# A change to a kernel

A Trainium2 kernel in Tile for eight cores. Each change is traced through the code before it is run; then its result is given, and at the end why.

## The inputs

From the reference program:

~~~python
D_MODEL = 2048
BATCH = 1
SEQ = 1024
DEPTH = 1
D_MIX = D_MODEL
RWKV_W = D_MIX // 2
HGRN_W = D_MIX - RWKV_W
RWKV_HEAD = 64
RWKV_HEADS = RWKV_W // RWKV_HEAD
HGRN_EXPAND = 128
HGRN_HEADS = HGRN_W // HGRN_EXPAND
HGRN_DV = HGRN_W // HGRN_HEADS
DECAY_LORA = 96
A_LORA = 96
CHUNK = 64
NORM_EPS = 1e-6
LNX_EPS = 64e-5
N_RWKV_COLS = 4 * RWKV_W + DECAY_LORA + A_LORA
N_HGRN_COLS = 4 * HGRN_W
N_IN = N_RWKV_COLS + N_HGRN_COLS
kernel_name = "hymba_rwkv7_hgrn2_layer"
_first_inputs = setup_float32
_narrow_inputs = setup_float32
_drawn_inputs = setup_float32
def setup_float32(seed: int = 0) -> dict:
    key = jax.random.key(0)
    ks = jax.random.split(key, 20)
    f32 = jnp.float32
    nrm = lambda k, s, sc: (jax.random.normal(k, s, f32) * sc)
    return {
        "x": nrm(ks[0], (BATCH, SEQ, D_MODEL), 1.0),
        "norm_g": 1.0 + nrm(ks[1], (DEPTH, D_MODEL), 0.02),
        "w_in": nrm(ks[2], (DEPTH, D_MODEL, N_IN), D_MODEL ** -0.5),
        "mu": jax.random.uniform(ks[3], (DEPTH, N_RWKV_COLS), f32, 0.0, 1.0),
        "w0": jax.random.uniform(ks[4], (DEPTH, RWKV_W), f32, -4.0, 0.0),
        "w2": nrm(ks[5], (DEPTH, DECAY_LORA, RWKV_W), 0.1),
        "a0": nrm(ks[6], (DEPTH, RWKV_W), 0.1),
        "a2": nrm(ks[7], (DEPTH, A_LORA, RWKV_W), 0.1),
        "k_k": 0.85 + nrm(ks[8], (DEPTH, RWKV_W), 0.02),
        "k_a": 1.0 + nrm(ks[9], (DEPTH, RWKV_W), 0.02),
        "r_k": nrm(ks[10], (DEPTH, RWKV_HEADS, RWKV_HEAD), 0.1),
        "lnx_w": 1.0 + nrm(ks[11], (DEPTH, RWKV_W), 0.02),
        "lnx_b": nrm(ks[12], (DEPTH, RWKV_W), 0.01),
        "hgrn_norm_g": 1.0 + nrm(ks[13], (DEPTH, HGRN_W), 0.02),
        "lb_param": nrm(ks[14], (DEPTH + 1, HGRN_W), 0.1),
        "w_out": nrm(ks[15], (DEPTH, D_MIX, D_MODEL), D_MIX ** -0.5),
        "final_g": 1.0 + nrm(ks[16], (D_MODEL,), 0.02),
    }
def setup_float32(seed=0):
    import zlib
    import numpy as np
    out = dict(_first_inputs(seed))
    spreads = {}
    factors = {'a0': 4.554,
     'k_k': 8.0,
     'k_a': 8.0,
     'lnx_w': 8.0,
     'lnx_b': 8.0,
     'hgrn_norm_g': 7.459,
     'final_g': 2.899}
    for name, (base, spread) in spreads.items():
        noise = np.random.default_rng([zlib.crc32(name.encode()), seed]).standard_normal(out[name].shape)
        drawn = base * np.exp(spread * noise) if base else spread * noise
        out[name] = __import__('jax').numpy.asarray(drawn.astype(out[name].dtype))
    for name, factor in factors.items():
        out[name] = (out[name] * factor).astype(out[name].dtype)
    return out
def setup_float32(seed=0):
    out = dict(_narrow_inputs(seed))
    wider = {'k_k': 11.39,
     'k_a': 3.76,
     'lnx_w': 5.09,
     'lnx_b': 10.34,
     'hgrn_norm_g': 4.25,
     'final_g': 3.26}
    for name, times in wider.items():
        mean = out[name].mean()
        out[name] = (mean + times * (out[name] - mean)).astype(out[name].dtype)
    return out
def setup_float32(seed=0):
    import zlib
    import numpy as np
    out = dict(_drawn_inputs(seed))
    spreads = {}
    factors = {}
    for name, (base, spread) in spreads.items():
        noise = np.random.default_rng([zlib.crc32(name.encode()), seed]).standard_normal(out[name].shape)
        drawn = base * np.exp(spread * noise) if base else spread * noise
        out[name] = __import__('jax').numpy.asarray(drawn.astype(out[name].dtype))
    for name, factor in factors.items():
        out[name] = (out[name] * factor).astype(out[name].dtype)
    return out
def setup_inputs():
    return {k: jnp.asarray(v).astype(jnp.bfloat16) for k, v in setup_float32(0).items()}
~~~

## The kernel

This version passes the check below. Parts that the changes do not touch are left out, as marked.

~~~python
from contextlib import ExitStack
from concourse import mybir
import concourse.bass as bass
from concourse.libnrt import (
    PhysicalAddress,
    get_dma_mask_from_physical,
    logical_to_physical_core_id,
)
from concourse.kernels.custom_comms.mesh import (
    tile_mesh_allgather_device,
    tile_mesh_alltoall_device,
)
F32 = mybir.dt.float32
BF = mybir.dt.bfloat16
AF = mybir.ActivationFunctionType
OP = mybir.AluOpType
RG = [list(range(8))]
ALL = ("core_a", "core_b", "hbm")
RK_COLS = 4096 + 192
NORM_EPS = 1e-6
LNX_EPS = 64e-5
C_W = 0.6065306597126334
def input_shard_spec():
    return {
        "w0": (None, ALL),
        "w2": (None, None, ALL),
        "a0": (None, ALL),
        "a2": (None, None, ALL),
        "k_k": (None, ALL),
        "k_a": (None, ALL),
        "r_k": (None, ALL, None),
        "lnx_w": (None, ALL),
        "lnx_b": (None, ALL),
        "hgrn_norm_g": (None, ALL),
        "lb_param": (None, ALL),
        "w_out": (None, None, ALL),
        "final_g": (ALL,),
    }
def kernel(tc, ins, outs):
    nc = tc.nc
    V, A, G, T, S = nc.vector, nc.scalar, nc.gpsimd, nc.tensor, nc.sync
    pid = nc.partition_id()
    x, w_in, out = ins["x"], ins["w_in"], outs[0]
    NS = mybir.DependencyInfo(mybir.DependencyClass.NoSync, mybir.DependencyReason.SCHED_ONLY)
    SY = mybir.DependencyInfo(mybir.DependencyClass.Sync, mybir.DependencyReason.DATA)
    with ExitStack() as es:
        cp = es.enter_context(tc.sbuf_pool(name="const", bufs=1))
        pp = es.enter_context(tc.psum_pool(name="psum", bufs=1))
        def C(shape, dt, name):
            return cp.tile(shape, dt, name=name)
        def H(shape, dt, name, bufs=1, tag=None):
            return hp.tile(shape, dt, name=name, tag=tag or name, bufs=bufs)
        def P(shape, dt, name, tag):
            return pp.tile(shape, dt, name=name, tag=tag, bufs=2)
        yr0 = C([128, 8192], BF, "yr0")
        wo = C([128, 16, 256], BF, "wo")
        xres = C([128, 8, 256], BF, "xres")
        fg = C([128, 256], BF, "fg")
        def flat(t):
            return t[:].rearrange("p a b -> p (a b)")
        xs = yr0[:, 0:2048]
        for g in range(2):
            S.dma_start(out=xs[32 * g : 32 * g + 32, :], in_=x[0, bass.ds(pid * 32 + 256 * g, 32), :])
        A.dma_start(out=xs[64:128, :], in_=x[0, bass.ds(pid * 64 + 512, 64), :])
        A.preload_act_table_set("exp_and_others")
        xe = C([48, 128], BF, "xe")
        for e, row in enumerate(((pid * 32 + 1023) % 1024, pid * 32 + 255, pid * 64 + 511)):
            G.dma_start(out=xe[16 * e : 16 * e + 16, :], in_=x[0, bass.ds(row, 1), :].rearrange("o (k p) -> (o k) p", p=128))
        ngr = C([18, 128], BF, "ngr")
        V.memset(ngr[:], 0.0)
        A.dma_start(out=ngr[0:16, :], in_=ins["norm_g"][0, :].rearrange("(k p) -> k p", p=128))
        A.dma_start(out=ngr[16:18, 0:96], in_=ins["mu"][0, 4096:4288].rearrange("(j c) -> j c", c=96))
        ws = [C([128, 16, 128], BF, f"ws{j}") for j in range(8)]
        w_v = w_in[0].rearrange("(k p) c -> p k c", p=128)
        def load_w(j):
            base = j * 1024 if j < 4 else RK_COLS + (j - 4) * 1024
            return S.dma_start(out=ws[j][:], in_=w_v[:, :, bass.ds(pid * 128 + base, 128)])
        wl = flat(wo).rearrange("p (k c) -> p k c", k=16)
        S.dma_start(out=wl, in_=w_in[0, :, 4096:4352].rearrange("(k p) c -> p k c", p=128))
        load_w(1)
        prow = C([32, 128], BF, "prow")
        V.memset(prow[:], 0.0)
        mu = ins["mu"][0, :]
        A.dma_start(out=prow[0:4, :], in_=mu[0:4096].rearrange("(j c) -> j c", c=1024)[:, bass.ds(pid * 128, 128)])
        ploads = [(prow[i : i + 1, :], ins[n][:, :]) for i, n in ((6, "w0"), (7, "a0"), (8, "k_k"), (9, "k_a"), (11, "lnx_w"), (12, "lnx_b"), (13, "hgrn_norm_g"))]
        ploads.append((prow[10:11, :], ins["r_k"].rearrange("a b c -> a (b c)")))
        ploads.append((prow[14:16, :], ins["lb_param"][:, :]))
        w2s = C([96, 128], BF, "w2s")
        a2s = C([96, 128], BF, "a2s")
        ploads += [(w2s[:], ins["w2"][0]), (a2s[:], ins["a2"][0])]
        def sel(ap, pattern, base, cm, op=OP.is_ge, fill=0.0):
            return G.affine_select(ap, ap, pattern, op, fill, base=base, channel_multiplier=cm)
        def grp(ap, g, lo, hi):
            ng = 128 // g
            n = ap.shape[1] // ng
            sel(ap, [[-g, ng], [0, n]], -lo, 1)
            return sel(ap, [[g, ng], [0, n]], hi - 1, -1)
        ident = C([128, 128], BF, "ident")
        G.memset(ident[:], 0.0)
        sel(ident[:], [[-1, 128]], 0, 1, OP.not_equal, 1.0)
        identb = ident[:].unsqueeze(1)
        for d_, s_ in ploads[0:6]:
            G.dma_start(out=d_, in_=s_)
        on128 = C([128, 128], BF, "on128")
        V.memset(on128[:], 1.0 / 128)
        later = C([128, 8], F32, "later")
        V.memset(later[:], 1.0)
        V.memset(later[:, 0:1], 0.0)
        nhalf = C([128, 1], F32, "nhalf")
        V.memset(nhalf[:], -0.5)
        cb = C([128, 4], F32, "cb")
        for i_, v_ in enumerate((5.545177444479562, LNX_EPS, NORM_EPS, 40.0)):
            V.memset(cb[:, i_ : i_ + 1], v_)
        sq = yr0[:, 2048:4096]
        ssq = C([128, 3], F32, "ssq")
        sq_i = A.activation(sq[:, 0:1024], xs[:, 0:1024], AF.Square, accum_out=ssq[:, 0:1])
        for d_, s_ in ploads[6:]:
            S.dma_start(out=d_, in_=s_)
        V.scalar_tensor_tensor(sq[:, 1024:2048], xs[:, 1024:2048], 1.0, xs[:, 1024:2048], OP.mult, OP.mult, accum_out=ssq[:, 2:3])
        V.tensor_tensor(ssq[:, 1:2], ssq[:, 0:1], ssq[:, 2:3], OP.add)
        V.tensor_scalar(ssq[:, 1:2], ssq[:, 1:2], 1.0 / 2048, NORM_EPS, OP.mult, OP.add)
        rs0 = C([128, 1], F32, "rs0")
        G.tensor_tensor(rs0[:], ssq[:, 1:2], nhalf[:, 0:1], OP.pow)
        par = C([128, 34], F32, "par")
        ppg = P([128, 18], BF, "ppg", "rg")
        T.transpose(ppg[:], ngr[:], ident[0:18, 0:18])
        V.tensor_copy(par[:, 16:34], ppg[:])
        V.tensor_scalar(sq, xs, rs0[:, 0:1], None, OP.mult)
        pxe = P([128, 48], BF, "pxe", "proj")
        T.transpose(pxe[:], xe[:], ident[0:48, 0:48])
        xet = C([128, 3, 16], BF, "xet")
        V.tensor_copy(xet[:], pxe[:].rearrange("p (e k) -> p e k", e=3))
        sqe = C([128, 48], BF, "sqe")
        V.tensor_tensor(sqe[:], xet[:].rearrange("p e k -> p (e k)"), xet[:].rearrange("p e k -> p (e k)"), OP.mult)
        pse = P([128, 48], F32, "pse", "proj")
        T.matmul(pse[:], lhsT=on128[:], rhs=sqe[:], start=True, stop=True)
        rse = C([128, 3], F32, "rse")
        V.reduce_sum(rse[:], pse[:].rearrange("p (e k) -> p e k", e=3), axis=mybir.AxisListType.X)
        V.tensor_scalar(rse[:], rse[:], 1.0 / 16, NORM_EPS, OP.mult, OP.add)
        G.tensor_tensor(rse[:], rse[:], nhalf[:].to_broadcast([128, 3]), OP.pow)
        V.tensor_tensor(rse[:, 0:1], rse[:, 0:1], later[:, bass.ds(pid, 1)], OP.mult)
        V.tensor_tensor(xet[:], xet[:], rse[:].unsqueeze(2).to_broadcast([128, 3, 16]), OP.mult)
        hne = C([128, 3, 16], BF, "hne")
        V.tensor_tensor(hne[:], xet[:], par[:, 16:32].unsqueeze(1).to_broadcast([128, 3, 16]), OP.mult)
        hn = flat(xres)
        hn0 = hn[:, 0:1024].rearrange("p (g k j) -> p g k j", g=2, k=16)
        hn1 = hn[:, 1024:2048].rearrange("p (k j) -> p k j", k=16)
        pts = []
        for kq in range(4):
            pt = P([128, 4, 128], BF, "pt", "inv" if kq % 2 else "hg")
            pts.append(pt)
            for k in range(4):
                T.transpose(pt[:, k, :], sq[:, 128 * (4 * kq + k) : 128 * (4 * kq + k) + 128], ident[:])
            ng = par[:, 16 + 4 * kq : 20 + 4 * kq]
            if kq == 1:
                for k in range(4):
                    A.activation(
                        hn0[:, :, 4 + k, :], pt[:, k, 0:64].rearrange("p (g j) -> p g j", g=2), AF.Copy, scale=ng[:, k : k + 1],
                    )
                continue
            hn_i = V.tensor_tensor(
                hn0[:, :, 4 * kq : 4 * kq + 4, :].rearrange("p g k j -> p k g j"),
                pt[:, :, 0:64].rearrange("p k (g j) -> p k g j", g=2),
                ng.unsqueeze(2).unsqueeze(3).to_broadcast([128, 4, 2, 32]), OP.mult,
            )
        for kq in range(4):
            i_ = V.tensor_tensor(
                hn1[:, 4 * kq : 4 * kq + 4, :], pts[kq][:, :, 64:128],
                par[:, 16 + 4 * kq : 20 + 4 * kq].unsqueeze(2).to_broadcast([128, 4, 64]), OP.mult,
            )
            tc.add_manual_dep(i_.ins, hn_i.ins.name, NS, reason="the first half goes first")
            hn1_i = i_
        hna_t = [cp.tile([128, 8256], BF, name=f"hna{h}") for h in range(2)]
        hna0 = hna_t[0][:, 0:8192].rearrange("p (g r k j) -> p g r k j", g=2, r=8, k=16)
        hna1 = hna_t[1][:, 0:8192].rearrange("p (r k j) -> p r k j", r=8, k=16)
        def gather(dst, src, stream):
            tile_mesh_allgather_device(tc, dst, src, "R P F -> S P R F", replica_groups=RG, stream=stream)
        for g in range(2):
            gather(hna0[:, g].rearrange("p r k j -> p r (k j)"), hn0[:, g].rearrange("p k j -> p (k j)"), g)
        ld = load_w(0)
        tc.add_manual_dep(ld.ins, hn1_i.ins.name, SY, reason="the gathers go first")
        lor = C([96, 2, 131], BF, "lor")
        V.memset(lor[:], 0.0)
        for ty in range(2):
            pl = P([128, 131], F32, "pl", "rg")
            for o, r in (
                (pl[0:96, 0:66].rearrange("p (g j) -> p g j", g=2)[:, :, 1:33], lambda k: hn0[:, :, k, :]),
                (pl[0:96, 67:131], lambda k: hn1[:, k, :]),
                (pl[0:96, 0:99].rearrange("p (e j) -> p e j", e=3)[:, :, 0], lambda k: hne[:, :, k]),
            ):
                for k in range(16):
                    T.matmul(o, lhsT=wl[:, k, 96 * ty : 96 * ty + 96], rhs=r(k), start=k == 0, stop=k == 15)
            lraw = C([96, 131], BF, f"lraw{ty}")
            A.activation(lraw[:], pl[0:96, :], AF.Copy)
            d = lor[:, ty, 1:131]
            V.tensor_tensor(d, lraw[:, 0:130], lraw[:, 1:131], OP.subtract)
            lor_i = V.scalar_tensor_tensor(d, d, par[0:96, 32 + ty : 33 + ty], lraw[:, 1:131], OP.mult, OP.add)
            if ty == 0:
                A.activation(d, d, AF.Tanh)
        lora = yr0[0:96, 4096:6192].rearrange("p (r a t) -> p r a t", r=8, a=2)
        gather(lora.rearrange("p r a t -> p r (a t)"), lor[:].rearrange("p a t -> p (a t)"), 2)
        def full(name, v, dt=BF):
            t = C([128, 128], dt, name)
            i_ = G.memset(t[:], v)
            tc.add_manual_dep(i_.ins, lor_i.ins.name, SY, reason="the gathers go first")
            return t
        bd1 = full("bd1", 1.0)
        sel(bd1[:], [[-64, 2], [0, 64]], 0, 1)
        sel(bd1[:], [[64, 2], [0, 64]], 63, -1)
        m_lt = full("m_lt", 1.0)
        sel(m_lt[:], [[1, 128]], -1, -1)
        m_tt1 = full("m_tt1", 0.0)
        G.memset(m_tt1[:].rearrange("p (g j) -> p g j", j=2)[:, :, 1], 1.0)
        grp(m_tt1[:], 2, 0, 1)
        sel(m_tt1[:], [[-1, 128]], 0, 1, OP.not_equal, 1.0)
        LEVELS = (2, 4, 8, 16, 32, 64)
        m_p, p1b = {}, {}
        for m in LEVELS:
            m_p[m] = C([128, 64], BF, f"m_p{m}")
            i_ = G.memset(m_p[m][:], 1.0)
            tc.add_manual_dep(i_.ins, lor_i.ins.name, SY, reason="the gathers go first")
            grp(m_p[m][:], 2 * m, m, 2 * m)
            sel(m_p[m][:], [[-2 * m, 64 // m], [-1, m]], 0, 1, OP.not_equal, 1.0)
            p1b[m] = C([128, 8, 128], BF, f"p1_{m}")
            i_ = V.tensor_copy(p1b[m][:], identb.to_broadcast([128, 8, 128]))
            tc.add_manual_dep(i_.ins, hn_i.ins.name, NS, reason="the norm goes first")
        bd64 = C([128, 128], BF, "bd64")
        V.tensor_scalar(bd64[:], bd1[:], 1.0 / 64, None, OP.mult)
        cen = C([128, 128], BF, "cen")
        V.tensor_tensor(cen[:], ident[:], bd64[:], OP.subtract)
        zer = C([128, 128], BF, "zer")
        V.memset(zer[:], 0.0)
# ... lines 233 to 242 left out
        for j in (2, 5, 6, 4, 3, 7):
            ld = load_w(j)
            tc.add_manual_dep(ld.ins, lor_i.ins.name, SY, reason="the gathers go first")
        hn1_go = G.tensor_copy(hn1[0:1, 0, 0:1], hn1[0:1, 0, 0:1])
        tc.add_manual_dep(hn1_go.ins, ld.ins.name, SY, reason="the sections go first")
        gather(hna1.rearrange("p r k j -> p r (k j)"), hn1.rearrange("p k j -> p (k j)"), 3)
        scr = C([1, 1], BF, "scr")
        hn1_in = G.tensor_copy(scr[:], hna_t[1][0:1, 0:1])
        m_h = {}
        for m in (8, 4):
            m_h[m] = C([128, 128], BF, f"m_h{m}")
            ms = G.memset(m_h[m][:], 0.0)
            if m == 8:
                tc.add_manual_dep(ms.ins, lor_i.ins.name, SY, reason="the gathers go first")
            else:
                tc.add_manual_dep(ms.ins, mask_i.ins.name, NS, reason="in order")
            G.memset(m_h[m][:].rearrange("p (g j) -> p g j", j=2 * m)[:, :, m : 2 * m], 1.0)
            mask_i = grp(m_h[m][:], 2 * m, 0, m)
        m_d4 = C([128, 128], BF, "m_d4")
        ms = G.memset(m_d4[:], 1.0)
        tc.add_manual_dep(ms.ins, mask_i.ins.name, NS, reason="in order")
        grp(m_d4[:], 4, 0, 4)
        sel(m_d4[:], [[1, 128]], 0, -1)
        ppar = P([128, 32], BF, "ppar", "rg")
        ppar_i = T.transpose(ppar[:], prow[:], ident[0:32, 0:32])
        V.tensor_copy(par[:, 0:16], ppar[:, 0:16])
        der = C([128, 16], F32, "der")
        V.tensor_scalar(der[:, 0:4], par[:, 0:4], -1.0, 1.0, OP.mult, OP.add)
        V.tensor_scalar(der[:, 4:6], par[:, 6:8], 0.5, None, OP.mult)
        V.tensor_scalar(der[:, 6:7], par[:, 9:10], 0.5, None, OP.mult)
        V.tensor_scalar(der[:, 7:8], par[:, 9:10], -0.5, 1.0, OP.mult, OP.add)
        V.tensor_tensor(der[:, 11:12], par[:, 14:15], par[:, 15:16], OP.subtract)
        phase_a = []
        phase_a.append(A.activation(der[:, 12:13], der[:, 11:12], AF.Tanh, scale=0.5))
        V.tensor_scalar(der[:, 13:14], der[:, 12:13], -0.5, 0.5, OP.mult, OP.add)
        V.tensor_scalar(der[:, 14:15], der[:, 12:13], 0.5, 0.5 + 2.4e-7, OP.mult, OP.add)
        def pc(i):
            return par[:, i : i + 1]
        def dc(i):
            return der[:, i : i + 1]
        lw_h = [C([128, 4, 129], F32, f"lw{h}") for h in range(2)]
        ta_h = [C([128, 512], BF, f"ta{h}") for h in range(2)]
        lw_aff = []
        for h in range(2):
            pw = P([128, 512], F32, "pw", "hg")
            pa = P([128, 512], F32, "pa", "hg")
            for ps, w_, ty in ((pw, w2s, 0), (pa, a2s, 1)):
                for g in range(2 - h):
                    lo, n_ = (67, 64) if h else (1 + 33 * g, 32)
                    T.matmul(ps[:, 256 * g : 256 * g + 8 * n_], lhsT=w_[:], rhs=lora[:, :, ty, lo : lo + n_], start=True, stop=True)
            V.memset(lw_h[h][:, :, 0:1], 0.0)
            lwv = lw_h[h][:, :, 1:129]
            phase_a.append(A.activation(lwv, pw[:].rearrange("p (b t) -> p b t", b=4), AF.Tanh, scale=0.5, bias=dc(4)))
            lw_aff.append(V.tensor_scalar(lwv, lwv, 0.5, 0.5, OP.mult, OP.add))
            phase_a.append(A.activation(ta_h[h][:], pa[:], AF.Tanh, scale=0.5, bias=dc(5)))
        pre6 = A.preload_act_table_set("natural_log_exp_and_others")
        for a_ in phase_a:
            tc.add_manual_dep(pre6.ins, a_.ins.name, NS, reason="act table order")
        exps = []
        def act(*a, **k):
            i_ = A.activation(*a, **k)
            if a[2] in (AF.Exp, AF.Ln):
                exps.append(i_)
                tc.add_manual_dep(i_.ins, pre6.ins.name, NS, reason="act table order")
            return i_
        hp = es.enter_context(tc.sbuf_pool(name="half", bufs=1, reuse_waits="tile"))
        late = [
            (wo[:], ins["w_out"][0].rearrange("(k p) c -> p k c", p=128)),
            (xres[:], x[0].rearrange("(n t) d -> t n d", t=128)[:, :, bass.ds(pid * 256, 256)]),
            (fg[:], ins["final_g"][:].unsqueeze(0).to_broadcast([128, 256])),
        ]
        for d_, s_ in late:
            ld = S.dma_start(out=d_, in_=s_)
            tc.add_manual_dep(ld.ins, hn1_in.ins.name, SY, reason="the gathers go first")
# ... lines 317 to 323 left out
        def v4(ap):
            return ap.rearrange("p (b t) -> p b t", b=4)
        def proj(h, j):
            ps = P([128, 512], F32, "proj", "proj")
            if h == 0 and j == 1:
                for g in range(2):
                    for k in range(16):
                        mm_i = T.matmul(
                            ps[:, 256 * g : 256 * g + 256], lhsT=ws[j][:, k, :], rhs=hna0[:, g, :, k, :], start=k == 0, stop=k == 15
                        )
                    if g == 0:
                        tc.add_manual_dep(ppar_i.ins, mm_i.ins.name, NS, reason="the projection goes first")
                return ps
            for k in range(16):
                rhs = hna1[:, :, k, :] if h else hna0[:, :, :, k, :].rearrange("p g r j -> p (g r) j")
                T.matmul(ps[:], lhsT=ws[j][:, k, :], rhs=rhs, start=k == 0, stop=k == 15)
            return ps
        def mixed(h, j):
            ps = proj(h, j)
            mp = H([128, 513], BF, "mp", 2)
            first = h == 0
            if h == 0:
                V.memset(mp[:, 0:1], 0.0)
            else:
                V.tensor_copy(mp[:, 0:1], carry[:, j : j + 1])
            cp_i = act(mp[:, 1:513], ps[:], AF.Copy, scale=pc(j))
            if first and j != 1:
                tc.add_manual_dep(cp_i.ins, phase_a[-1].ins.name, NS, reason="lora first")
            if h == 0:
                cy_i = V.tensor_copy(carry[:, j : j + 1], mp[:, 512:513])
            o = H([128, 512], BF, f"mx{j}")
            st_i = V.scalar_tensor_tensor(o[:], ps[:], dc(j), mp[:, 0:512], OP.mult, OP.add)
            return o
        def sigm(o, z):
            e_ = H([128, 512], F32, "sg", 2)
            zc = H([128, 512], BF, "tmp", 2)
            V.tensor_scalar(zc[:], z[:], -40.0, None, OP.max)
            act(e_[:], zc[:], AF.Exp, scale=-1.0)
            act(e_[:], e_[:], AF.Ln, bias=1.0)
            act(o[:], e_[:], AF.Exp, scale=-1.0)
        def tokmajor(src, dst, tag):
            pt = P([128, 4, 128], BF, "ptk", tag)
            for b in range(4):
                T.transpose(pt[:, b, :], src[:, 128 * b : 128 * b + 128], ident[:])
            act(dst, pt[:], AF.Copy)
        def rwkv(h):
            R = {}
            lw, ta = lw_h[h], ta_h[h]
            gc = H([128, 4, 129], F32, "gc")
            V.tensor_tensor_scan(
                gc[:].rearrange("p b t -> p (b t)"), scm1[:].rearrange("p b t -> p (b t)"),
                lw[:].rearrange("p b t -> p (b t)"), 0.0, OP.mult, OP.add,
            )
            wr = H([128, 3, 4], F32, "wr", 2)
            act(wr[:, 0, :], gc[:, :, 64], AF.Exp, scale=-C_W)
            gd = lw
            V.tensor_tensor(gd[:], gc[:], gc[:, :, 64:65].to_broadcast([128, 4, 129]), OP.subtract)
            act(wr[:, 1, :], gd[:, :, 128], AF.Exp, scale=-C_W)
            V.tensor_tensor(wr[:, 2, 0:3], wr[:, 1, 0:3], wr[:, 0, 1:4], OP.mult)
# ... lines 383 to 390 left out
            kkr = H([128, 512], BF, "kkr")
            V.tensor_scalar(kkr[:], kx[:], pc(8), None, OP.mult)
            ksq = H([128, 512], BF, "tmp", 2)
            V.tensor_tensor(ksq[:], kkr[:], kkr[:], OP.mult)
            pn = P([128, 512], F32, "pn", "rg")
            T.matmul(pn[:], lhsT=bd1[:], rhs=ksq[:], start=True, stop=True)
            nn = H([128, 512], F32, "fr")
# ... lines 398 to 406 left out
            aneg = H([128, 512], BF, "tmp", 2)
            V.tensor_scalar(aneg[:], ta[:], -0.5, -0.5, OP.mult, OP.add)
            V.tensor_tensor(bet[:], kkn[:], aneg[:], OP.mult)
            V.tensor_tensor(bet[:], bet[:], e_n[:], OP.mult)
            k2 = H([128, 512], BF, "k2")
            V.tensor_scalar(k2[:], ta[:], dc(6), dc(7), OP.mult, OP.add)
            V.tensor_tensor(k2[:], k2[:], kx[:], OP.mult)
            kh = H([128, 512], BF, "kh")
# ... lines 415 to 418 left out
            rk = H([128, 512], BF, "rk")
            V.tensor_scalar(rk[:], rx[:], pc(10), None, OP.mult)
            V.tensor_tensor(rk[:], rk[:], k2[:], OP.mult)
            def amat(l, r, hd, dst, pool):
                ps = P([128, 4, 128], F32, "pam", "rg")
                for b in range(4):
                    T.matmul(
# ... lines 426 to 430 left out
                if pool:
                    act(dst, ps[:], AF.Copy)
                    G.affine_select(dst, dst, [[0, 4], [1, 128]], OP.is_ge, 0.0, base=0, channel_multiplier=-1)
                else:
                    V.tensor_tensor(dst, ps[:], m_lt[:].unsqueeze(1).to_broadcast([128, 4, 128]), OP.mult)
            lt = H([128, 8, 128], BF, "lt")
            tm = H([128, 8, 128], BF, "tm")
# ... lines 438 to 441 left out
            def hs(t, hd):
                return t[:, 4 * hd : 4 * hd + 4, :]
            for hd in range(2):
                amat(bet, alp, hd, hs(lt, hd), False)
            V.tensor_tensor(lt[:], lt[:], identb.to_broadcast([128, 8, 128]), OP.add)
            V.tensor_tensor(tt[:], lt[:], m_tt1[:].unsqueeze(1).to_broadcast([128, 8, 128]), OP.mult)
            ptm = P([128, 8, 128], BF, "ptm", "inv")
            for i in range(8):
                T.transpose(ptm[:, i, :], tt[:, i, :], ident[:])
            act(tm[:], ptm[:], AF.Copy)
            for m in LEVELS:
                def hc(ap, q):
                    if len(ap.shape) == 3:
                        return ap.rearrange("p i (g q m) -> p i g q m", q=2, m=m)[:, :, :, q, :]
                    return ap.rearrange("p (g q m) -> p g q m", q=2, m=m)[:, :, q, :]
                def pgm(ap):
                    return ap.rearrange("p i (g m) -> p i g m", m=m)
                p1 = p1b[m]
                pq = P([128, 8, 64], F32, "pq", "inv")
                for i in range(8):
                    T.matmul(pq[:, i, :], lhsT=lt[:, i, :], rhs=hc(tm[:, i, :], 0), start=True, stop=True)
                V.tensor_tensor(
                    hc(p1[:], 0), pgm(pq[:]),
                    m_p[m][:].rearrange("p (g m) -> p g m", m=m).unsqueeze(1).to_broadcast([128, 8, 64 // m, m]), OP.mult,
                )
                if m < 64:
                    pt2 = P([128, 8, 64], F32, "pt2", "inv")
                    for i in range(8):
                        T.matmul(pt2[:, i, :], lhsT=tt[:, i, :], rhs=hc(p1[:, i, :], 0), start=True, stop=True)
                pqt = P([128, 8, 64], F32, "pqt", "inv")
                for i in range(8):
                    T.matmul(pqt[:, i, :], lhsT=p1[:, i, :], rhs=hc(tt[:, i, :], 1), start=True, stop=True)
                if m < 64:
                    act(hc(tm[:], 0), pgm(pt2[:]), AF.Copy)
                act(hc(tt[:], 1), pgm(pqt[:]), AF.Copy)
            vx = mixed(h, 2)
            xa = H([128, 4, 2, 128], BF, "xa")
            tokmajor(alp, xa[:, :, 1, :], "rg")
            bt_t = H([128, 4, 128], BF, "bt_t")
            tokmajor(bet, bt_t[:], "rg")
            kh_t = H([128, 4, 128], BF, "kh_t")
            tokmajor(kh, kh_t[:], "rg")
            vx_t = H([128, 4, 128], BF, "vx_t")
            tokmajor(vx, vx_t[:], "rg")
            for hd in range(2):
                amat(kh, alp, hd, hs(ak, hd), False)
                amat(bet, rh, hd, hs(rb, hd), True)
                amat(kh, rh, hd, hs(rkm, hd), True)
            pbn = P([128, 512], F32, "pbn", "rg")
            T.matmul(pbn[:], lhsT=bd1[:], rhs=rk[:], start=True, stop=True)
            bon = H([128, 512], BF, "bon", 1, "kkr")
            V.tensor_tensor(bon[:], pbn[:], vx[:], OP.mult)
            px = P([128, 4, 128], F32, "px", "rg")
            for b in range(4):
                for hd in range(2):
                    sl = slice(64 * hd, 64 * hd + 64)
                    T.matmul(px[:, b, sl], lhsT=ak[:, 4 * hd + b, :], rhs=vx_t[:, b, sl], start=True, stop=True)
            act(xa[:, :, 0, :], px[:], AF.Copy)
            ua = H([128, 4, 2, 128], BF, "ua", 1, "tm")
            for bb in range(2):
                pu = P([128, 2, 2, 128], F32, "pu", "inv")
                for b2 in range(2):
                    for hd in range(2):
                        b, sl = 2 * bb + b2, slice(64 * hd, 64 * hd + 64)
                        T.matmul(pu[:, b2, :, sl], lhsT=tt[:, 4 * hd + b, :], rhs=xa[:, b, :, sl], start=True, stop=True)
                act(ua[:, 2 * bb : 2 * bb + 2], pu[:], AF.Copy)
            pm = P([128, 4, 128], F32, "pm", "inv")
            pnn = P([128, 4, 128], F32, "pnn", "inv")
            for b in range(4):
                T.matmul(pm[:, b, :], lhsT=ua[:, b, 1, :], rhs=bt_t[:, b, :], start=True, stop=True)
# ... lines 512 to 514 left out
            for hd in range(2):
                sl = slice(64 * hd, 64 * hd + 64)
                V.tensor_tensor(mbd[sl, :, sl], pm[sl, :, sl], ident[sl, sl].unsqueeze(1).to_broadcast([64, 4, 64]), OP.add)
                V.tensor_tensor(nbd[sl, :, sl], pnn[sl, :, sl], wr[sl, 2, :].unsqueeze(2).to_broadcast([64, 4, 64]), OP.mult)
            pr = P([128, 4, 128], F32, "pr", "rg")
            for b in range(4):
                for hd in range(2):
                    sl = slice(64 * hd, 64 * hd + 64)
                    T.matmul(pr[sl, b, :], lhsT=ua[:, b, 1, sl], rhs=rb[:, 4 * hd + b, :], start=True, stop=True)
            rt = H([128, 4, 128], BF, "rt", 1, "e_c")
            V.tensor_tensor(rt[:], pr[:], v4(rh[:]), OP.add)
            py = P([128, 4, 128], F32, "py", "rg")
            for b in range(4):
                for hd in range(2):
                    sl = slice(64 * hd, 64 * hd + 64)
                    T.matmul(py[sl, b, :], lhsT=ua[:, b, 0, sl], rhs=rb[:, 4 * hd + b, :], start=b == 0, stop=False, skip_group_check=True)
                    T.matmul(py[sl, b, :], lhsT=vx_t[:, b, sl], rhs=rkm[:, 4 * hd + b, :], start=False, stop=False, skip_group_check=True)
            st = state["r"]
            if h == 1:
                st0_ = H([128, 128], BF, "st", 6)
                V.tensor_scalar(st0_[:], st[:], wr[:, 0, 0:1], None, OP.mult)
                st = st0_
            for b in range(4):
                if not (h == 1 and b == 3):
                    pst = P([128, 128], F32, "pst", "inv")
                    T.matmul(pst[:], lhsT=mbd[:, b, :], rhs=st[:], start=True, stop=True)
                    stn = H([128, 128], BF, "st", 6)
                    V.scalar_tensor_tensor(stn[:], pst[:], wr[:, 2, b : b + 1], nbd[:, b, :], OP.mult, OP.add)
                T.matmul(py[:, b, :], lhsT=st[:], rhs=rt[:, b, :], start=False, stop=b == 3, skip_group_check=True)
                st = stn
            state["r"] = st
            yb = H([128, 512], BF, "yb", 2, "tmp")
            act(yb[:], py[:].rearrange("p b t -> p (b t)"), AF.Copy)
            pc_ = P([128, 512], F32, "pc_", "rg")
            T.matmul(pc_[:], lhsT=cen[:], rhs=yb[:], start=True, stop=True)
            ysq = H([128, 512], BF, "tmp", 2)
            act(ysq[:], pc_[:], AF.Square)
            pv = P([128, 512], F32, "pv", "rg")
            T.matmul(pv[:], lhsT=bd64[:], rhs=ysq[:], start=True, stop=True)
            rv = H([128, 512], F32, "fr")
# ... lines 555 to 557 left out
            V.tensor_tensor(yn[:], pc_[:], rv[:], OP.mult)
            V.tensor_scalar(yn[:], yn[:], pc(11), pc(12), OP.mult, OP.add)
            V.tensor_tensor(yn[:], yn[:], bon[:], OP.add)
            R["yn"] = yn
            return R
        def gate_r(h):
            gx = mixed(h, 3)
            gs = H([128, 512], BF, "gs", 1, "e_n")
            sigm(gs, gx)
            return gx, gs
        def gate_h(h):
            pg = proj(h, 7)
            hg = H([128, 512], BF, "hgt", 1, "hq")
            act(hg[:], pg[:], AF.Copy)
            gh = H([128, 512], BF, "gh", 1, "e_p")
            sigm(gh, hg)
            return hg, gh
        def fill(am, mask, ps):
            V.copy_predicated(am[:], mask[:].bitcast(mybir.dt.uint16).unsqueeze(1).to_broadcast([128, 4, 128]), ps[:])
# ... lines 577 to 622 left out
                def sp(t, q):
                    return t[:].rearrange("p (g q m) -> p g q m", q=2, m=m)[:, :, q, :]
# ... lines 625 to 683 left out
        for ty in range(2):
            yrt[0, ty, 0] = yr0[:, 4096 * ty : 4096 * ty + 4096].rearrange("p (r t) -> p r t", r=8)
        for (ty, u), j in (((0, 0), 1), ((0, 1), 0), ((1, 0), 2), ((1, 1), 5)):
            yrt[1, ty, u] = flat(ws[j]).rearrange("p (r t) -> p r t", r=8)
        def exchange(h, ty, y, g):
            V.tensor_tensor(y[:], y[:], g[0][:], OP.mult)
            V.tensor_tensor(ysb[h][ty][:], y[:], g[1][:], OP.mult)
            if h == 0:
                gather(yrt[0, ty, 0], ysb[h][ty][:], ty)
            else:
                for u in range(2):
                    gather(yrt[1, ty, u], ysb[h][ty][:, 256 * u : 256 * u + 256], 4 + 2 * ty + u)
        oas = {}
        last = {}
        def after(eng, i_):
            if eng in last:
                tc.add_manual_dep(i_.ins, last[eng].ins.name, NS, reason="order of the output stage")
            last[eng] = i_
        def part(n, ps, ty, opens=True):
            for k in range(8 * ty, 8 * ty + 8):
                if n < 4:
                    l_ = yrt[0, ty, 0][:, k % 8, 128 * n : 128 * n + 128]
                else:
                    l_ = yrt[1, ty, (n - 4) // 2][:, k % 8, 128 * (n % 2) : 128 * (n % 2) + 128]
                i_ = T.matmul(ps, lhsT=l_, rhs=wo[:, k, :], start=opens and k == 0, stop=k == 15, skip_group_check=True)
        opp = {}
        def first_type(n):
            opp[n] = P([128, 256], F32, "oproj", "proj" if n < 6 else "inv")
            part(n, opp[n], 0)
# ... lines 713 to 748 left out
        def stats(n):
            sr = srs[n] = H([128, 2], F32, "sr", 4)
            after("v", V.reduce_sum(sr[:, 0:1], oas[n][:, :, 256:258].bitcast(F32).rearrange("p r o -> p (r o)"), axis=mybir.AxisListType.X))
            after("a", act(sr[:, 1:2], sr[:, 0:1], AF.Ln, scale=1.0 / 2048, bias=cb[:, 2:3]))
            after("a", act(sr[:, 1:2], sr[:, 1:2], AF.Exp, scale=-0.5))
        def write(n):
            ov = oas[n][:, :, 0:256]
            after("v", V.tensor_scalar(ov, ov, srs[n][:, 1:2], None, OP.mult))
            return S.dma_start(out=out[0, 128 * n : 128 * n + 128, :].rearrange("t (r c) -> t r c", r=8), in_=ov)
# ... lines 758 to 796 left out
        for n in range(4, 8):
            outproj(n)
            if n in (4, 7):
                tc.add_manual_dep(late.pop(0).ins, last["a"].ins.name, SY, reason="the pieces go first")
# ... lines 801 to 805 left out
~~~

## The check

Each version is built for the chip and then run in the instruction-level simulator with its race detector on. The run must end, and the outputs must be finite and agree with the reference within bounds. A version can fail by a data race, a semaphore race, a deadlock, NaN or inf, wrong values, a read of memory that it has not written, or a refusal by the build. The simulator fills memory that was never written with NaN and refuses most reads of bytes that still belong to an earlier tile. Tile gives a tile its slot at its first write; tiles of one tag take their slots in the order in which the code first writes them, while other ready work may be reordered; a deadlock over slots is found when the kernel is built.

## Change 1, to the kernel above

~~~diff
--- before.py
+++ after.py
@@ -59,25 +59,25 @@
         def flat(t):
             return t[:].rearrange("p a b -> p (a b)")
         xs = yr0[:, 0:2048]
-        for g in range(2):
-            S.dma_start(out=xs[32 * g : 32 * g + 32, :], in_=x[0, bass.ds(pid * 32 + 256 * g, 32), :])
-        A.dma_start(out=xs[64:128, :], in_=x[0, bass.ds(pid * 64 + 512, 64), :])
-        A.preload_act_table_set("exp_and_others")
-        xe = C([48, 128], BF, "xe")
-        for e, row in enumerate(((pid * 32 + 1023) % 1024, pid * 32 + 255, pid * 64 + 511)):
-            G.dma_start(out=xe[16 * e : 16 * e + 16, :], in_=x[0, bass.ds(row, 1), :].rearrange("o (k p) -> (o k) p", p=128))
-        ngr = C([18, 128], BF, "ngr")
-        V.memset(ngr[:], 0.0)
-        A.dma_start(out=ngr[0:16, :], in_=ins["norm_g"][0, :].rearrange("(k p) -> k p", p=128))
-        A.dma_start(out=ngr[16:18, 0:96], in_=ins["mu"][0, 4096:4288].rearrange("(j c) -> j c", c=96))
+        for c in range(2):
+            cs = slice(1024 * c, 1024 * c + 1024)
+            for g in range(2):
+                S.dma_start(out=xs[32 * g : 32 * g + 32, cs], in_=x[0, bass.ds(pid * 32 + 256 * g, 32), cs])
+            A.dma_start(out=xs[64:128, cs], in_=x[0, bass.ds(pid * 64 + 512, 64), cs])
+        ngr = C([16, 128], BF, "ngr")
+        A.dma_start(out=ngr[:], in_=ins["norm_g"][0, :].rearrange("(k p) -> k p", p=128))
+        mlr = C([2, 128], BF, "mlr")
+        V.memset(mlr[:], 0.0)
+        A.dma_start(out=mlr[:, 0:96], in_=ins["mu"][0, 4096:4288].rearrange("(j c) -> j c", c=96))
         ws = [C([128, 16, 128], BF, f"ws{j}") for j in range(8)]
         w_v = w_in[0].rearrange("(k p) c -> p k c", p=128)
-        def load_w(j):
+        def load_w(j, eng=S):
             base = j * 1024 if j < 4 else RK_COLS + (j - 4) * 1024
-            return S.dma_start(out=ws[j][:], in_=w_v[:, :, bass.ds(pid * 128 + base, 128)])
+            return eng.dma_start(out=ws[j][:], in_=w_v[:, :, bass.ds(pid * 128 + base, 128)])
         wl = flat(wo).rearrange("p (k c) -> p k c", k=16)
-        S.dma_start(out=wl, in_=w_in[0, :, 4096:4352].rearrange("(k p) c -> p k c", p=128))
-        load_w(1)
+        A.dma_start(out=wl, in_=w_in[0, :, 4096:4352].rearrange("(k p) c -> p k c", p=128))
+        load_w(1, A)
+        A.preload_act_table_set("exp_and_others")
         prow = C([32, 128], BF, "prow")
         V.memset(prow[:], 0.0)
         mu = ins["mu"][0, :]
@@ -103,54 +103,41 @@
             G.dma_start(out=d_, in_=s_)
         on128 = C([128, 128], BF, "on128")
         V.memset(on128[:], 1.0 / 128)
-        later = C([128, 8], F32, "later")
-        V.memset(later[:], 1.0)
-        V.memset(later[:, 0:1], 0.0)
         nhalf = C([128, 1], F32, "nhalf")
         V.memset(nhalf[:], -0.5)
         cb = C([128, 4], F32, "cb")
         for i_, v_ in enumerate((5.545177444479562, LNX_EPS, NORM_EPS, 40.0)):
             V.memset(cb[:, i_ : i_ + 1], v_)
         sq = yr0[:, 2048:4096]
-        ssq = C([128, 3], F32, "ssq")
-        sq_i = A.activation(sq[:, 0:1024], xs[:, 0:1024], AF.Square, accum_out=ssq[:, 0:1])
+        ssq = C([128, 5], F32, "ssq")
+        for c in range(2):
+            lo = 1024 * c
+            A.activation(sq[:, lo : lo + 544], xs[:, lo : lo + 544], AF.Square, accum_out=ssq[:, 2 * c : 2 * c + 1])
+            V.scalar_tensor_tensor(
+                sq[:, lo + 544 : lo + 1024], xs[:, lo + 544 : lo + 1024], 1.0, xs[:, lo + 544 : lo + 1024],
+                OP.mult, OP.mult, accum_out=ssq[:, 2 * c + 1 : 2 * c + 2],
+            )
         for d_, s_ in ploads[6:]:
             S.dma_start(out=d_, in_=s_)
-        V.scalar_tensor_tensor(sq[:, 1024:2048], xs[:, 1024:2048], 1.0, xs[:, 1024:2048], OP.mult, OP.mult, accum_out=ssq[:, 2:3])
-        V.tensor_tensor(ssq[:, 1:2], ssq[:, 0:1], ssq[:, 2:3], OP.add)
-        V.tensor_scalar(ssq[:, 1:2], ssq[:, 1:2], 1.0 / 2048, NORM_EPS, OP.mult, OP.add)
+        V.reduce_sum(ssq[:, 4:5], ssq[:, 0:4], axis=mybir.AxisListType.X)
+        V.tensor_scalar(ssq[:, 4:5], ssq[:, 4:5], 1.0 / 2048, NORM_EPS, OP.mult, OP.add)
         rs0 = C([128, 1], F32, "rs0")
-        G.tensor_tensor(rs0[:], ssq[:, 1:2], nhalf[:, 0:1], OP.pow)
+        G.tensor_tensor(rs0[:], ssq[:, 4:5], nhalf[:, 0:1], OP.pow)
         par = C([128, 34], F32, "par")
-        ppg = P([128, 18], BF, "ppg", "rg")
-        T.transpose(ppg[:], ngr[:], ident[0:18, 0:18])
-        V.tensor_copy(par[:, 16:34], ppg[:])
-        V.tensor_scalar(sq, xs, rs0[:, 0:1], None, OP.mult)
-        pxe = P([128, 48], BF, "pxe", "proj")
-        T.transpose(pxe[:], xe[:], ident[0:48, 0:48])
-        xet = C([128, 3, 16], BF, "xet")
-        V.tensor_copy(xet[:], pxe[:].rearrange("p (e k) -> p e k", e=3))
-        sqe = C([128, 48], BF, "sqe")
-        V.tensor_tensor(sqe[:], xet[:].rearrange("p e k -> p (e k)"), xet[:].rearrange("p e k -> p (e k)"), OP.mult)
-        pse = P([128, 48], F32, "pse", "proj")
-        T.matmul(pse[:], lhsT=on128[:], rhs=sqe[:], start=True, stop=True)
-        rse = C([128, 3], F32, "rse")
-        V.reduce_sum(rse[:], pse[:].rearrange("p (e k) -> p e k", e=3), axis=mybir.AxisListType.X)
-        V.tensor_scalar(rse[:], rse[:], 1.0 / 16, NORM_EPS, OP.mult, OP.add)
-        G.tensor_tensor(rse[:], rse[:], nhalf[:].to_broadcast([128, 3]), OP.pow)
-        V.tensor_tensor(rse[:, 0:1], rse[:, 0:1], later[:, bass.ds(pid, 1)], OP.mult)
-        V.tensor_tensor(xet[:], xet[:], rse[:].unsqueeze(2).to_broadcast([128, 3, 16]), OP.mult)
-        hne = C([128, 3, 16], BF, "hne")
-        V.tensor_tensor(hne[:], xet[:], par[:, 16:32].unsqueeze(1).to_broadcast([128, 3, 16]), OP.mult)
+        ppg = P([128, 16], BF, "ppg", "rg")
+        T.transpose(ppg[:], ngr[:], ident[0:16, 0:16])
+        V.tensor_copy(par[:, 16:32], ppg[:])
+        drs = C([128, 128], BF, "drs")
+        V.tensor_scalar(drs[:], ident[:], rs0[:, 0:1], None, OP.mult)
         hn = flat(xres)
         hn0 = hn[:, 0:1024].rearrange("p (g k j) -> p g k j", g=2, k=16)
         hn1 = hn[:, 1024:2048].rearrange("p (k j) -> p k j", k=16)
         pts = []
         for kq in range(4):
-            pt = P([128, 4, 128], BF, "pt", "inv" if kq % 2 else "hg")
+            pt = P([128, 4, 128], F32, "pt", "inv" if kq % 2 else "hg")
             pts.append(pt)
             for k in range(4):
-                T.transpose(pt[:, k, :], sq[:, 128 * (4 * kq + k) : 128 * (4 * kq + k) + 128], ident[:])
+                T.matmul(pt[:, k, :], lhsT=xs[:, 128 * (4 * kq + k) : 128 * (4 * kq + k) + 128], rhs=drs[:], start=True, stop=True)
             ng = par[:, 16 + 4 * kq : 20 + 4 * kq]
             if kq == 1:
                 for k in range(4):
@@ -179,24 +166,35 @@
             gather(hna0[:, g].rearrange("p r k j -> p r (k j)"), hn0[:, g].rearrange("p k j -> p (k j)"), g)
         ld = load_w(0)
         tc.add_manual_dep(ld.ins, hn1_i.ins.name, SY, reason="the gathers go first")
+        pml = P([128, 2], BF, "pml", "proj")
+        T.transpose(pml[:], mlr[:], ident[0:2, 0:2])
+        V.tensor_copy(par[:, 32:34], pml[:])
         lor = C([96, 2, 131], BF, "lor")
-        V.memset(lor[:], 0.0)
+        lraw = C([96, 2, 131], BF, "lraw")
+        lmx = C([96, 2, 131], BF, "lmx")
+        V.memset(lraw[:], 0.0)
         for ty in range(2):
-            pl = P([128, 131], F32, "pl", "rg")
+            pl = P([128, 128], F32, "pl", "rg")
             for o, r in (
-                (pl[0:96, 0:66].rearrange("p (g j) -> p g j", g=2)[:, :, 1:33], lambda k: hn0[:, :, k, :]),
-                (pl[0:96, 67:131], lambda k: hn1[:, k, :]),
-                (pl[0:96, 0:99].rearrange("p (e j) -> p e j", e=3)[:, :, 0], lambda k: hne[:, :, k]),
+                (pl[0:96, 0:64].rearrange("p (g j) -> p g j", g=2), lambda k: hn0[:, :, k, :]),
+                (pl[0:96, 64:128], lambda k: hn1[:, k, :]),
             ):
                 for k in range(16):
                     T.matmul(o, lhsT=wl[:, k, 96 * ty : 96 * ty + 96], rhs=r(k), start=k == 0, stop=k == 15)
-            lraw = C([96, 131], BF, f"lraw{ty}")
-            A.activation(lraw[:], pl[0:96, :], AF.Copy)
-            d = lor[:, ty, 1:131]
-            V.tensor_tensor(d, lraw[:, 0:130], lraw[:, 1:131], OP.subtract)
-            lor_i = V.scalar_tensor_tensor(d, d, par[0:96, 32 + ty : 33 + ty], lraw[:, 1:131], OP.mult, OP.add)
+            mul = par[0:96, 32 + ty : 33 + ty]
+            w = lraw[:, ty, :]
+            A.activation(w[:, 0:66].rearrange("p (g j) -> p g j", g=2)[:, :, 1:33], pl[0:96, 0:64].rearrange("p (g j) -> p g j", g=2), AF.Copy)
+            V.tensor_copy(w[:, 67:131], pl[0:96, 64:128])
+            V.tensor_scalar(lor[:, ty, 0:34:33], w[:, 32:66:33], mul, None, OP.mult)
+            V.tensor_scalar(lor[:, ty, 66:67], w[:, 130:131], mul, None, OP.mult)
+            d = lmx[:, ty, :] if ty == 0 else lor[:, ty, :]
+            for lo, hi in ((1, 33), (34, 66), (67, 131)) if ty else ((1, 131),):
+                V.tensor_tensor(d[:, lo:hi], w[:, lo - 1 : hi - 1], w[:, lo:hi], OP.subtract)
+                lor_i = V.scalar_tensor_tensor(d[:, lo:hi], d[:, lo:hi], mul, w[:, lo:hi], OP.mult, OP.add)
             if ty == 0:
-                A.activation(d, d, AF.Tanh)
+                V.tensor_copy(lor[:, 0, 1:68:33], d[:, 1:68:33])
+                A.activation(lor[:, 0, 2:66].rearrange("p (g j) -> p g j", g=2)[:, :, 0:31], d[:, 2:66].rearrange("p (g j) -> p g j", g=2)[:, :, 0:31], AF.Tanh)
+                A.activation(lor[:, 0, 68:131], d[:, 68:131], AF.Tanh)
         lora = yr0[0:96, 4096:6192].rearrange("p (r a t) -> p r a t", r=8, a=2)
         gather(lora.rearrange("p r a t -> p r (a t)"), lor[:].rearrange("p a t -> p (a t)"), 2)
         def full(name, v, dt=BF):
@@ -280,6 +278,13 @@
             return par[:, i : i + 1]
         def dc(i):
             return der[:, i : i + 1]
+        def firsts(r0, r1, a0, a1, e0, e1):
+            return lora[:, r0:r1, a0:a1, 1 + 33 * e0 : 2 + 33 * (e1 - 1) : 33]
+        def lasts(r0, r1, e0, e1):
+            return lora[:, r0:r1, :, 33 * e0 : 1 + 33 * (e1 - 1) : 33]
+        V.tensor_tensor(firsts(1, 8, 0, 2, 0, 3), firsts(1, 8, 0, 2, 0, 3), lasts(0, 7, 0, 3), OP.add)
+        V.tensor_tensor(firsts(0, 1, 0, 2, 1, 3), firsts(0, 1, 0, 2, 1, 3), lasts(7, 8, 0, 2), OP.add)
+        A.activation(firsts(0, 8, 0, 1, 0, 3), firsts(0, 8, 0, 1, 0, 3), AF.Tanh)
         lw_h = [C([128, 4, 129], F32, f"lw{h}") for h in range(2)]
         ta_h = [C([128, 512], BF, f"ta{h}") for h in range(2)]
         lw_aff = []
~~~

### Trace

1. The diff, hunk by hunk.
 - Loads: `xs` comes in two column halves of 1024. `xe` is dropped. `ngr` shrinks to [16,128], a new `mlr` [2,128] holds the two mu rows, and `load_w` gains `eng=S`. `wl` and `ws[1]` move to the ACT queue, with the table preload after them.
 - Norm: `later` is dropped, `ssq` grows to [128,5], and each half is split at 544 between ACT and DVE. The edge-token blocks (`pxe`, `pse`, `rse`, `hne`) go. `drs` is new, and `pt` becomes F32 filled by matmuls (tags "hg", "inv").
 - LoRA: `pml` (tag "proj") is new. `lraw` and `lmx` [96,2,131] are new, the memset moves from `lor` to `lraw`, and `pl` narrows to 128 columns. `lor` is now filled piecewise.
 - After the gather: `firsts`, `lasts`, two adds and a Tanh work on `lora`.

2. Are all bytes of `xs` written before use? For c=0 `cs` is 0:1024 and for c=1 it is 1024:2048. Rows 0:32 and 32:64 arrive on SP and rows 64:128 on ACT, so six DMAs cover 128 x 2048. Squares read 0:544, 544:1024, 1024:1568 and 1568:2048, each inside one half. Tile tracks these dependencies, so the loads are awaited.

3. `ssq`: ACT accumulates into columns 0 and 2, DVE into 1 and 3. `V.reduce_sum(ssq[:, 4:5], ssq[:, 0:4], ...)` then reads four written columns and writes the fifth. `rs0` reads column 4. The sum covers all 2048 features, as the division by 2048 requires.

4. Is the matmul form of the transpose right? The output is `lhsT.T @ rhs`, with `lhsT` being [token, feature] and `drs` the diagonal of `rs0`. So `pt[feature, k, token]` is x times that token's scale. `pt` in F32 is 4*128*4 = 2048 bytes, exactly the one bank that the Trainium skill's PSUM page allows per matmul output. Each k opens with `start=True`, which clears status bits over the bank but not data, and nothing accumulates over k. The finished columns survive. The scale is rounded to bf16 in `drs`, while the scaled data are not rounded until `hn`; the total rounding stays of the same size.

5. `par` columns: `ppg` fills 16:32 from `ngr`, all of whose 16 rows the DMA writes. `pml` fills 32:34 from `mlr`, which is memset and then gets columns 0:96. `pml` is bf16 with 2 elements per partition, one whole 4-byte word, so the paired write of a 2-byte transpose fits. Its reader `mul` follows in program order.

6. `pl`: the first group writes 0:64 as two runs of 32, the second writes 64:128. Both groups end before the other starts in queue order, so the second `start` disturbs only bits. ACT reads 0:64 and DVE reads 64:128 of one bank. Could that be a collision? Tile serializes two engines on the same bank, so the reads are kept apart.

7. `lraw`: the memset covers [96,2,131]. ACT writes `w[:, 0:66]` grouped as 2 x 33, positions 1..32, hence columns 1..32 and 34..65. DVE writes 67..130. Columns 0, 33 and 66 remain zero. The layout therefore has three runs: 1..32, 34..65 and 67..130, with boundaries at 0, 33 and 66.

8. Which columns of `lor` are written for ty=1? `lor[:, 1, 0:34:33]` gives 0 and 33, from `w` columns 32 and 65. `66:67` takes `w[130]`. The loop writes 1..32, 34..65 and 67..130 into `d`, which is `lor[:, 1, :]`. That is all 131 columns. Columns 1, 34 and 67 lack the previous token's share, because the left neighbour in `w` is zero; the later add is meant to supply it.

9. Which columns of `lor` are written for ty=0? Here `d` is `lmx[:, 0, :]`, so the loop writes `lmx` 1..130 and nothing of `lor`. The writes to `lor` are:
 - `tensor_scalar`: 0 and 33, then 66.
 - `lor[:, 0, 1:68:33]`: 1, 34, 67.
 - `lor[:, 0, 68:131]`: 68..130.
 - the grouped Tanh, `lor[:, 0, 2:66].rearrange("p (g j) -> p g j", g=2)[:, :, 0:31]`.

10. Does the grouped Tanh cover 2..32 and 35..65? The slice 2:66 has 64 columns, and g=2 makes j=32. Group 0 spans 2..33 and group 1 spans 34..65. Taking 0:31 gives 2..32 and 34..64. The period of the layout is 33 while this view's period is 32, so the second run is one column early.

11. The union for ty=0 is 0..64 without a gap, then 66..130. Column 65 of `lor[:, 0, :]`, on 96 partitions, has no writer. Column 34, copied raw, is overwritten by Tanh of an incomplete mix. Does another line write column 65? The old `V.memset(lor[:], 0.0)` has become `V.memset(lraw[:], 0.0)`, a different tile. `lor` is a constant-pool tile with bufs=1 and its own name, and the printed code has no further write to it. The question stays open in favour of a fault.

12. Who reads it? `gather(lora..., lor[:].rearrange("p a t -> p (a t)"), 2)` sends all 262 columns, column 65 among them. The read happens on every core, on any schedule, since no write is merely late; there is none. What it would fetch is the simulator's NaN fill. It would land in `lora[:, r, 0, 65]` for all r, and the `pw` matmul for h=0, g=1 reads `lora[:, :, 0, 34:66]`, then Tanh makes `lw`.

13. Remaining places, briefly. `firsts(1,8,0,2,0,3)` names columns 1, 34, 67 of ranks 1..7, and `lasts(0,7,0,3)` names 0, 33, 66 of ranks 0..6: a token's predecessor is the previous rank's last, consistent. For rank 0 the columns 34 and 67 take `lasts(7,8,0,2)`, columns 0 and 33 of rank 7, also consistent, and token 0 gets no share. Outputs are in place with identical patterns, all start at partition 0, and have three free dims. With column 34 already passed through Tanh, the last activation applies it a second time there, a finite wrong value that comes later than the gather.

14. Removed names include `later`, `xe`, `pxe`, `xet`, `sqe`, `pse`, `rse`, `hne`, `sq_i`. No printed surviving line uses them; the left-out lines (233 to 242 among them) cannot be checked. The moved ACT-queue loads have only tracked readers (`wl` in the LoRA matmuls, `ws[1]` in `proj`).

15. Weighing. The certain fault is the unwritten column 65 of `lor[:, 0, :]`, read whole by the third gather. The wrong value in column 34 is also certain but needs a finished run to show. NaN further on is the consequence of the same read, so the read of never-written memory is met first. The forecast is a failure by that read, with some chance that it is reported as NaN instead.

Verdict before the run: it reads memory that it has not written, or goes out of bounds (chance of passing: 3 in 100).

### Result

The version read memory that it had not written, or went out of bounds.

~~~text
concourse.bass_interp.WorkerFailure: Worker process crashed during simulation: 2 (exit code 1), 3 (exit code 1), 4 (exit code 1), 5 (exit code 1), 7 (exit code 1)
Worker 2 raised RuntimeError: Attempt to read data for sbuf tensor lor_229 (id: 33) accessed memory that's partially uninitialized
(The other workers' errors are in this exception's `raised`, and on stderr.)
~~~

## Trying a fix

Steps 10 and 11 found this fault. The tensor `lor_229` of worker 2's message is `lor`, whose column 65 in `lor[:, 0, :]` stays unwritten. The Tanh view needs period 33, starting at column 1 and taking 1:32, in both operands; this also keeps column 34 raw.

~~~diff
--- before.py
+++ after.py
@@ -194,5 +194,5 @@
             if ty == 0:
                 V.tensor_copy(lor[:, 0, 1:68:33], d[:, 1:68:33])
-                A.activation(lor[:, 0, 2:66].rearrange("p (g j) -> p g j", g=2)[:, :, 0:31], d[:, 2:66].rearrange("p (g j) -> p g j", g=2)[:, :, 0:31], AF.Tanh)
+                A.activation(lor[:, 0, 1:67].rearrange("p (g j) -> p g j", g=2)[:, :, 1:32], d[:, 1:67].rearrange("p (g j) -> p g j", g=2)[:, :, 1:32], AF.Tanh)
                 A.activation(lor[:, 0, 68:131], d[:, 68:131], AF.Tanh)
         lora = yr0[0:96, 4096:6192].rearrange("p (r a t) -> p r a t", r=8, a=2)
~~~

The slice 1:67 has 66 columns, so its groups are 1..33 and 34..66, and 1:32 selects 2..32 and 35..65. With the other writes every column 0..130 is written once, and columns 1, 34 and 67 reach the later add before any Tanh. The patch adds no tile or instruction. What remains is a fault behind the gather that the first read hid, such as the in-place strided adds on `lora` or left-out lines; this seems unlikely. Chance of passing: 88 in 100.

The patched version passed the check.

The run confirms that the patched version passes, and with it the whole change; it was not run on a chip. The patch cures the fault, adds no order and gives up nothing of the change. No run tested the Tanh on column 34 alone. The forecast's "columns 1, 34 and 67 reach the later add" is not so for column 1 of rank 0: there the add names only `firsts(0, 1, 0, 2, 1, 3)`, columns 34 and 67.

## Why change 1 failed

The rule that decides is that a gather may not read bytes never written; it comes from the stated check, whose simulator follows written memory. Before the change `V.memset(lor[:], 0.0)` and the full-width `d = lor[:, ty, 1:131]` protected these bytes.

A chip would be harmed too: by the code, column 65 would carry stale bytes into the decay of one token per rank, and column 34 would get Tanh twice (not run).

The trace in hindsight. Steps 10 to 12 decided it. The second fault of step 13, Tanh twice on column 34, is real by the code, and the patched version does not have it. The pass bears out the operands of `firsts` and `lasts`, about which the fix had left a doubt, for the simulator only.

Step 13's "have three free dims" holds for the shapes: `firsts(1,8,0,2,0,3)` has 7, 2 and 3, and the Tanh's `firsts(0,8,0,1,0,3)` has 8, 1 and 3, since a slice of one keeps its dim. Step 14 rested partly on left-out lines.

To carry over. When a full memset of a tile is replaced by piecewise writes, list the columns that each slice and grouped view covers and compare the union with what the reader takes; a grouped view must have the layout's period, here 33, not 32.
